# A change to a kernel

A Trainium2 kernel in raw Bass. Each change is traced through the code before it is run; then its result is given, and at the end why.

## The inputs

From the reference program:

~~~python
D_MODEL = 1024
BATCH = 1
SEQ = 512
DEPTH = 2
CHUNK = 64
N_MIXERS = 3
Q_BLOCK = 128
EPS = 1e-6
ROPE_THETA = 10000.0
NEG = -1e30
H_A = 16
DH_A = 64
H_IDX = 8
D_IDX = 64
D_IDX_ROPE = 32
TOPK_MAX = 256
T5_BUCKETS = 32
T5_MAX_DIST = 128
A_IN = 3 * H_A * DH_A + H_IDX * D_IDX + D_IDX + H_IDX
H_B = 16
Q_LORA = 256
KV_LORA = 128
QK_NOPE = 64
QK_ROPE = 32
V_DIM = 64
B_DOWN = Q_LORA + KV_LORA + QK_ROPE
H_C = 16
DH_C = 64
LEFT_CHUNKS = 8
REL_MAX_PAST = 128
REL_SPAN = REL_MAX_PAST + CHUNK
D_FF = 2816
CONV_W = 3
N_A = (DEPTH + 2) // N_MIXERS
N_B = (DEPTH + 1) // N_MIXERS
N_C = DEPTH // N_MIXERS
kernel_name = 'hybrid_chunk_causal_dsa_mla_band_convffn'
_drawn_inputs = setup_inputs
def setup_inputs(seed: int = 0) -> dict:
    key = jax.random.key(seed)
    ks = iter(jax.random.split(key, 32))
    f32 = jnp.float32
    def dense(shape, fan_in):
        return jax.random.normal(next(ks), shape, f32) * fan_in ** -0.5
    def gain(shape):
        return 1.0 + 0.05 * jax.random.normal(next(ks), shape, f32)
    def small(shape, s):
        return s * jax.random.normal(next(ks), shape, f32)
    return {
        'x': jax.random.normal(next(ks), (BATCH, SEQ, D_MODEL), f32),
        'norm_mix': gain((DEPTH, D_MODEL)),
        'norm_ffn': gain((DEPTH, D_MODEL)),
        't5_bias': small((T5_BUCKETS, H_A), 0.5),
        'a_w_in': dense((N_A, D_MODEL, A_IN), D_MODEL),
        'a_q_norm': gain((N_A, DH_A)),
        'a_k_norm': gain((N_A, DH_A)),
        'a_kidx_norm': gain((N_A, D_IDX)),
        'a_w_out': dense((N_A, H_A * DH_A, D_MODEL), H_A * DH_A),
        'b_w_down': dense((N_B, D_MODEL, B_DOWN), D_MODEL),
        'b_q_a_norm': gain((N_B, Q_LORA)),
        'b_kv_a_norm': gain((N_B, KV_LORA)),
        'b_w_uq': dense((N_B, Q_LORA, H_B * (QK_NOPE + QK_ROPE)), Q_LORA),
        'b_w_ukv': dense((N_B, KV_LORA, H_B * (QK_NOPE + V_DIM)), KV_LORA),
        'b_q_norm': gain((N_B, QK_NOPE + QK_ROPE)),
        'b_k_norm': gain((N_B, QK_NOPE + QK_ROPE)),
        'b_w_out': dense((N_B, H_B * V_DIM, D_MODEL), H_B * V_DIM),
        'c_w_in': dense((N_C, D_MODEL, 3 * H_C * DH_C), D_MODEL),
        'c_q_norm': gain((N_C, DH_C)),
        'c_k_norm': gain((N_C, DH_C)),
        'c_rel_bias': small((N_C, H_C, REL_SPAN), 0.5),
        'c_w_out': dense((N_C, H_C * DH_C, D_MODEL), H_C * DH_C),
        'f_w_up': dense((DEPTH, D_MODEL, 2 * D_FF), D_MODEL),
        'f_conv_w': dense((DEPTH, CONV_W, 2 * D_FF), CONV_W),
        'f_conv_b': small((DEPTH, 2 * D_FF), 0.01),
        'f_w_down': dense((DEPTH, D_FF, D_MODEL), D_FF),
    }
def setup_inputs(seed=0):
    import zlib
    import numpy as np
    out = dict(_drawn_inputs(seed))
    spreads = {}
    factors = {'a_q_norm': 5.39,
     'a_k_norm': 5.29,
     'b_q_a_norm': 8.0,
     'b_kv_a_norm': 5.328,
     'b_q_norm': 8.0,
     'b_k_norm': 8.0,
     'f_conv_b': 5.37}
    for name, (base, spread) in spreads.items():
        noise = np.random.default_rng([zlib.crc32(name.encode()), seed]).standard_normal(out[name].shape)
        drawn = base * np.exp(spread * noise) if base else spread * noise
        out[name] = __import__('jax').numpy.asarray(drawn.astype(out[name].dtype))
    for name, factor in factors.items():
        out[name] = (out[name] * factor).astype(out[name].dtype)
    return out
~~~

## The kernel

This version passes the check below. Parts that the changes do not touch are left out, as marked.

~~~python
from contextlib import ExitStack
import numpy as np
import concourse.bass as bass
from concourse import mybir
F32 = mybir.dt.float32
F32R = mybir.dt.float32r
BF16 = mybir.dt.bfloat16
ALU = mybir.AluOpType
ACT = mybir.ActivationFunctionType
AX = mybir.AxisListType.X
P = 128
S = 512
D = 1024
KD = D // P
T = S // P
# ... lines 16 to 22 left out
H = 16
DH = 64
PAIRS = H // 2
H_IDX = 8
D_IDX = 64
ROT = 32
HALF = ROT // 2
TOPK = min(256, S // 4)
A_QI = 3 * D
A_KI = A_QI + H_IDX * D_IDX
A_SMALL = D_IDX + H_IDX
A_IN = A_KI + A_SMALL
Q_LORA = 256
KV_LORA = 128
B_DOWN = Q_LORA + KV_LORA + ROT
DB = DH + ROT
# ... lines 39 to 43 left out
SLOT = 2048
BLOCK_N = [128 * (b + 1) for b in range(T)]
ROW = sum(BLOCK_N)
UNITS = 3 * PAIRS
U_PARTS = (((1, 0, 256), (0, 256, 128)), ((2, 0, 384),), ((3, 0, 512),))
# ... lines 49 to 56 left out
SUMS_BANK = (4, 0, 4, 0)
# ... lines 58 to 61 left out
U_A = 0
U_AOUT = U_A + 16
U_UP = [U_AOUT + KD, 0]
U_DOWN = [U_UP[0] + 2 * UP_STEPS, 0]
U_B = U_DOWN[0] + FT
U_BOUT = U_B + 6
# ... lines 68 to 70 left out
A_CHUNKS = [(A_KI, A_SMALL, "ki"), (A_QI, 512, "qi"), (0, 512, "q"), (512, 512, "q"),
            (D, 512, "k"), (D + 512, 512, "k"), (2 * D, 512, "v"), (2 * D + 512, 512, "v")]
# ... lines 73 to 76 left out
QI_FROM = 1
# ... lines 78 to 82 left out
def rows_done(c, t):
    return T * (c - 1) + t + 1 - QI_FROM
def unit_words(u):
# ... lines 86 to 91 left out
    if u < U_B:
        return D
    if u < U_BOUT:
        return (4 * B_DOWN, 4 * B_DOWN, QW, QW, D, D)[u - U_B]
# ... lines 96 to 105 stand in the diff
    i, j = u // 3, u % 3
    return i + 1 if out_by_scalar(u, e) else 5 * i + 2 * j + e + 1
class Chain:
    def __init__(self, eng, sem):
        self.eng, self.sem, self.count = eng, sem, 0
# ... lines 111 to 114 left out
def hybrid_layers_kernel(nc, xt, vectors, t5_bias, a_in_wide, a_in_small, a_w_out, b_w_down, b_w_uq,
# ... lines 116 to 118 left out
    with ExitStack() as ctx:
        def sb(name, shape, dt=F32, scope=ctx):
            return scope.enter_context(nc.sbuf_tensor(name, shape, dt))
        def sem(name):
            return ctx.enter_context(nc.semaphore(name))
        xT = sb("xT", [P, KD, S])
        raw = sb("raw", [P, 2, SLOT])
        w_hi = sb("w_hi", [P, 2, SLOT], F32R)
        w_lo = sb("w_lo", [P, 2, SLOT], F32R)
# ... lines 128 to 143 left out
        ident = con[:, 0:P]
# ... lines 145 to 151 left out
        rstd = sb("rstd", [P, T])
# ... lines 153 to 164 left out
        rope_tmp = sb("rope_tmp", [P, 2, H * HALF])
        sb("pad_level", [P, 112])
        with ExitStack() as scope:
            h_hi = sb("h_hi", [P, KD, S], F32R, scope)
            h_lo = sb("h_lo", [P, KD, S], F32R, scope)
        with ExitStack() as scope:
            tok96 = sb("tok96", [P, 3, QW], F32, scope)
# ... lines 172 to 177 stand in the diff
        sb("pad_h0", [P, S])
        probs2 = sb("probs2", [P, 2, S])
        toep_a1, toep_b0 = sb("toep_a1", [P, S]), sb("toep_b0", [P, S])
        probs = [probs0, probs1, probs2, probs3]
        probsT = [sb(f"probsT{j}", [P, 2, S]) for j in range(2)]
        toep = [[rope_tmp[:].rearrange("p a n -> p (a n)"), toep_a1], [toep_b0, toep_b1]]
        with ExitStack() as scope:
            qT = sb("qT", [P, 16, S], F32, scope)
        a_hi = sb("a_hi", [P, 2, S], F32R)
        a_lo = sb("a_lo", [P, 2, S], F32R)
        u_in = sb("u_in", [P, 4, S + 4])
        cv = sb("cv", [P, 4, S])
        rbc = sb("rbc", [P, S])
        diag = sb("diag", [P, T, P])
        sb("pad_q", [P, 16 * S - (4 * S + 4 * (S + 4) + 4 * S + 2 * S)])
        ps = ctx.enter_context(nc.psum_tensor("ps", [P, 8, 512], F32))
# ... lines 194 to 213 left out
        SC_AT = {1: 0, 2: 256, 3: 640}
        w_raw = [sem("w_raw0"), sem("w_raw1")]
        w_first, w_first_hi, w_first_lo = sem("w_first"), sem("w_first_hi"), sem("w_first_lo")
        w_hi_upper, w_lo_upper = sem("w_hi_upper"), sem("w_lo_upper")
        w_hi_done = sem("w_hi_done")
        w_lo_done = sem("w_lo_done")
# ... lines 220 to 238 left out
        pa_half = sem("pa_half")
        pa_done = sem("pa_done")
# ... lines 241 to 249 left out
        v_free = sem("v_free")
        ki_rot = sem("ki_rot")
        tp_done = sem("tp_done")
        tp_out = sem("tp_out")
# ... lines 254 to 263 left out
        pt_act = [sem(f"pt_act{n}") for n in range(2)]
# ... lines 265 to 270 stand in the diff
        r_used = [sem(f"r_used{n}") for n in range(4)]
        r_done = [sem(f"r_done{n}") for n in range(4)]
# ... lines 273 to 297 left out
        a_out_v = a_w_out[0].rearrange("(k p) n -> k p n", p=P)
# ... lines 299 to 303 left out
        def _(sp):
            def load(u, src, dst=None, k=None):
                s = u % 2 if k is None else k
                if not isinstance(u, int) or u >= 2:
                    sp.wait_ge(w_lo_done, u - 1)
                sp.dma_start(dst if dst is not None else raw[:, s, :], src).then_inc(w_raw[s], 16)
# ... lines 310 to 323 left out
            for c in range(2, len(A_CHUNKS)):
                for s in range(2):
                    load(U_A + 2 * c + s, a_in_wide[c - 1, s])
                if c == 2:
                    sp.wait_ge(rows_sb, 2)
                    sp.dma_start(bias_rows, bias_sb).then_inc(bias_out, 16)
                if c == 3:
# ... lines 331 to 353 stand in the diff
                        load(U_UP[l] + 2 * i + s, f_up[l, i, s], raw[:, s, :], s)
                with sp.Fori(0, FT // 2) as i:
                    for s in range(2):
                        load(U_DOWN[l] + 2 * i + s, down_v[l][2 * i + s], raw[:, s, 0:D], s)
# ... lines 358 to 373 left out
        def _(pool):
# ... lines 375 to 411 left out
            def normed(n, u):
                slot = u % 4
                for e in range(2):
                    if e == 0:
                        pool.wait_ge(r_ok[n], u + 1)
                    for p, (b, at, w) in enumerate(U_PARTS[u % 3]):
                        x = probs[slot][:, e, at:at + w]
                        ins = pool.tensor_scalar(x, x, inv_sum[:, slot, e, p:p + 1], 1.0, ALU.mult, ALU.mult)
                    ins.then_inc(p_ok[n], 1)
            for u in range(POOL_LO[0], POOL_LO[1]):
                pool.wait_ge(w_hi_done, u + 1)
                pool.wait_ge(w_lo_done, u)
                s = u % 2
                pool.tensor_tensor(w_lo[:, s, :], raw[:, s, :], w_hi[:, s, :].bitcast(F32), ALU.subtract)\
# ... lines 426 to 454 left out
        def _(sc):
            chain = Chain(sc, act_seq)
            def hi(u, free=None, n=None, k=None):
                s = u % 2 if k is None else k
                n = unit_words(u) if n is None else n
                sc.wait_ge(w_raw[s], 8 * (u - s) + 16)
                if free is not None:
                    sc.wait_ge(*free)
                sc.activation(w_hi[:, s, 0:n], raw[:, s, 0:n], ACT.Copy).then_inc(w_hi_done, 1)
# ... lines 464 to 516 left out
            def turned_out(kind, half, t):
# ... lines 518 to 526 left out
                elif kind == "q":
                    sc.activation(qT[:, 4 * half:4 * half + 4, cols], bank, ACT.Identity,
                                  scale=q_scale[:, 0:1]).then_inc(tp_out, 1)
                else:
                    sc.activation(act[:, 8 + 4 * half:12 + 4 * half, cols], bank, ACT.Copy)\
                        .then_inc(tp_out, 1)
            def exps(n, u, e):
                slot = u % 4
                sc.wait_ge(l_ok[n], 2 * u + e + 1)
                for p, (b, at, w) in enumerate(U_PARTS[u % 3]):
                    x = probs[slot][:, e, at:at + w]
# ... lines 538 to 556 stand in the diff
                        chain.then_wait(sc.activation(ki_sq, ki_raw[:, t, 0:D_IDX], ACT.Square,
                                                      scale=rstd[:, t:t + 1], accum_out=small[:, t, 0:1]))
                        sc.activation(small[:, t, 1:2], small[:, t, 0:1], ACT.Sqrt, bias=eps[:, 0:1],
                                      scale=1.0 / D_IDX).then_inc(ki_root, 1)
                if c == 2:
                    turned_out("ki", 0, 0)
                for t in token_tiles(kind):
                    if kind == "qi":
                        sc.wait_ge(pa_done, rows_done(c, t))
                        sc.activation(qi_tok[0][:, t, :], ps[:, t, 0:n], ACT.Identity,
                                      scale=rstd[:, t:t + 1]).then_inc(qi_raw, 1)
                    elif kind in "qk":
# ... lines 569 to 582 stand in the diff
                        if b == 2:
                            hi(U_A + 2 * c + 3, (pa_done, rows_done(c, T - 1)))
# ... lines 585 to 590 left out
                            ixn += 1
# ... lines 592 to 627 stand in the diff
                    sc.activation(w_hi[:, 0, D:D + half], raw[:, 0, D:D + half], ACT.Copy).then_inc(w_hi_upper, 1)
                    order = ORDER[n_next]
                    for j, k in enumerate(order):
# ... lines 631 to 769 left out
        def _(dve):
            chain = Chain(dve, dve_seq)
            def lo(u, n=None, k=None):
                if isinstance(u, int):
                    if POOL_LO[0] <= u < POOL_LO[1]:
                        return
                    if u == POOL_LO[1]:
                        dve.wait_ge(w_lo_done, u)
                s = u % 2 if k is None else k
                n = unit_words(u) if n is None else n
                dve.wait_ge(w_hi_done, u + 1)
                dve.tensor_tensor(w_lo[:, s, 0:n], raw[:, s, 0:n], w_hi[:, s, 0:n].bitcast(F32), ALU.subtract)\
                    .then_inc(w_lo_done, 1)
# ... lines 783 to 833 left out
            def logits(n, u):
                i, slot = u // 3, u % 4
                for e in range(2):
                    if n == 0 and u % 3 == 0:
                        dve.wait_ge(toep_in[i % 2][e], 16 * (i // 2 + 1))
                    add = toep[i % 2][e] if n == 0 else corner
                    dve.wait_ge(s_ok[n], 2 * u + e + 1)
                    for p, (b, at, w) in enumerate(U_PARTS[u % 3]):
                        dve.nop(nofuse=True)
                        ins = dve.tensor_tensor_reduce(probs[slot][:, e, at:at + w],
                                                       ps[:, score_bank(u, e), at:at + w], add[:, S - w:S],
                                                       -1.0, BIG, ALU.add, ALU.min,
                                                       neg_max[:, slot, e, p:p + 1])
                    ins.then_inc(l_ok[n], 1)
            def inverse_sums(n, u):
                slot, parts = u % 4, len(U_PARTS[u % 3])
                dve.wait_ge(e_ok[n], 2 * u + 2)
                dve.reciprocal(inv_sum[:, slot, :, 0:parts], sums[:, slot, :, 0:parts]).then_inc(r_ok[n], 1)
# ... lines 852 to 854 left out
            for c, (c0, n, kind) in list(enumerate(A_CHUNKS))[1:]:
# ... lines 856 to 862 stand in the diff
                    chain.then_wait(dve.memset(mask[:, MASK_AT[0]:MASK_AT[0] + P], 0.0))
                    dve.memset(mask[0:CHUNK, MASK_AT[0] + CHUNK:MASK_AT[0] + P], NEG).then_inc(keep_ok, 1)
                    for t in range(T):
                        dve.wait_ge(ki_root, t + 1)
                        chain.then_wait(dve.reciprocal(small[:, t, 2:3], small[:, t, 1:2]))
                        chain.then_wait(dve.tensor_tensor(small[:, t, 3:4], small[:, t, 2:3], rstd[:, t:t + 1],
                                                          ALU.mult))
                        dve.scalar_tensor_tensor(ki_tok[:, t, 0:D_IDX], ki_raw[:, t, 0:D_IDX], small[:, t, 3:4],
# ... lines 871 to 876 stand in the diff
                        rotate_queries(t)
                    elif kind in "qk":
# ... lines 879 to 888 left out
                        dve.scalar_tensor_tensor(qi_tok[c % 2][:, t, :].rearrange("p (h d) -> p h d", d=DH),
                                                 ps[:, t, :].rearrange("p (h d) -> p h d", d=DH),
                                                 rstd[:, t:t + 1],
                                                 hf[:, 0, 0:8].unsqueeze(2).to_broadcast([P, 8, DH]),
                                                 ALU.mult, ALU.mult).then_inc(pa_free, 1)
                    among = TOPK_AMONG.get(c, 0)
# ... lines 895 to 907 stand in the diff
                        at, w = SC_AT[b], BLOCK_N[b]
                        for h in range(H_IDX):
# ... lines 910 to 914 left out
                            else:
                                dve.wait_ge(ix_acc, ixn)
                                dve.scalar_tensor_tensor(score[:, at:at + w], relu[ixn % 3][:, 0:w],
                                                         wi[:, b, h:h + 1], score[:, at:at + w],
                                                         ALU.mult, ALU.add).then_inc(ix_acc, 1)
                            ixn += 1
                        dve.wait_ge(ix_acc, ixn)
                        chain.then_wait(dve.memset(score[0:CHUNK, at + w - CHUNK:at + w], SCORE_OUT))
# ... lines 923 to 954 stand in the diff
                    dve.wait_ge(w_hi_upper, n + 1)
                    dve.tensor_tensor(w_lo[:, 0, D:D + half], raw[:, 0, D:D + half],
                                      w_hi[:, 0, D:D + half].bitcast(F32), ALU.subtract).then_inc(w_lo_upper, 1)
# ... lines 958 to 1117 left out
        def _(pe):
# ... lines 1119 to 1140 left out
            def scores(n, u):
                i, j = u // 3, u % 3
                if u >= 2:
                    pe.wait_ge(l_ok[n], 2 * (u - 2) + 2)
                if n == 0:
                    if i == 0:
                        pe.wait_ge(keep_ok, 2 + j)
                    for e in range(2):
                        pe.matmul(ps[:, score_bank(u, e), 0:U_COLS[j]], ident16[:],
                                  mask[:, U_MASK[j]:U_MASK[j] + U_COLS[j]], start=True, stop=False)
                    for b, at, w in U_PARTS[j]:
                        for e in range(2):
                            part, rows = slice(e * DH, (e + 1) * DH), slice(b * P, (b + 1) * P)
                            ins = pe.matmul(ps[:, score_bank(u, e), at:at + w], qT[part, i, rows],
                                            act[part, 8 + i, 0:w], start=False,
                                            stop=at + w == U_COLS[j])
                            if at + w == U_COLS[j]:
                                ins.then_inc(s_ok[n], 1)
                else:
                    if j == 0 and i == 2:
                        pe.wait_ge(k_ev_act, 2 * T)
                    if j == 0 and i == 4:
                        pe.wait_ge(k_ev_dve, 2 * T)
                    for e in range(2):
                        for b, at, w in U_PARTS[j]:
                            ins = pe.matmul(ps[:, score_bank(u, e), at:at + w],
                                            qT[0:DB, 2 * i + e, b * P:(b + 1) * P],
                                            act[0:DB, 8 + 2 * i + e, 0:w], start=True, stop=True)
                        ins.then_inc(s_ok[n], 1)
            def rows(c, s, t, tiles):
# ... lines 1171 to 1179 stand in the diff
                    pe.wait_ge(ix_relu, 2 * (p - 1))
                for n in (2 * p, 2 * p + 1):
                    h = n % H_IDX
# ... lines 1183 to 1189 stand in the diff
                        pe.wait_ge(w_first_lo, 1)
                        for t in token_tiles(kind):
                            rows(c, s, t, (0, 1))
                    pe.wait_ge(w_lo_done, U_A + 2 * c + s + 1)
# ... lines 1194 to 1200 left out
                    for t in range(T):
                        if s == 0 and c == 2 and t >= QI_FROM:
# ... lines 1203 to 1210 stand in the diff
                                if beside != 3:
                                    index_pair(p)
                                ins = rows(c, s, t, (kk,))
# ... lines 1214 to 1221 left out
                        if c == 1 and s == 0 and t == 0:
                            pe.wait_ge(ki_out, 1)
                            pe.wait_ge(c_in, 16 * 2)
                            for j in range(T):
                                ins = pe.transpose(ps[:, 7, j * P:j * P + A_SMALL],
                                                   a_sq[0:A_SMALL, j * P:(j + 1) * P],
                                                   ident[0:A_SMALL, 0:A_SMALL])
# ... lines 1229 to 1241 stand in the diff
                            pe.wait_ge(qi_rot, 2 * (t + 1 - QI_FROM))
# ... lines 1243 to 1253 left out
                        for p in range(4):
# ... lines 1255 to 1276 stand in the diff
                    pe.wait_ge(pt_dve[n], outs_before(u, 0))
                else:
                    pe.wait_ge(pt_dve[n], outs_before(u, 1))
                if j == 0 and i:
                    pe.wait_ge(o_out[n], i)
                for c, (b, kb) in enumerate(MIX_AT[j]):
                    for e in range(2):
                        h = 2 * i + e
                        ins = pe.matmul(ps[e * DH:(e + 1) * DH, 7, b * P:(b + 1) * P],
                                        v[:, kb, h * DH:(h + 1) * DH], probsT[u % 2][:, e, c * P:(c + 1) * P],
                                        start=kb == 0, stop=kb == b)
                if j == 2:
                    ins.then_inc(o_ok[n], 1)
            def tile_product(d, b, start, stop):
# ... lines 1291 to 1306 stand in the diff
                        mix(n, s - 1)
                    if s == UNITS - 2:
                        early_rows(2 * n, 0)
# ... lines 1310 to 1315 stand in the diff
                        pe.wait_ge(w_lo_done, u0 + 2 * i + b + 1)
                        pe.wait_ge(r_lo[n], 2 * i + b + 1)
                        for d in range(KD) if n % 2 or not first else (4, 5, 6, 7):
                            if first and b == 0 and n % 2 == 0 and d == 4:
                                pe.wait_ge(pt_act[n // 2], PAIRS)
                                pe.wait_ge(pt_dve[n // 2], 5 * PAIRS)
                            if first and b == 0 and n % 2 == 0 and d == 7:
                                pe.wait_ge(o_out[n // 2], PAIRS)
                            if first and b == 0 and d == 4 and n % 2:
# ... lines 1325 to 1343 stand in the diff
                    s, part = q // 2, q % 2
                    if part == 0:
                        pe.wait_ge(w_lo_done, U_UP[l] + 2 * i + s + 1)
# ... lines 1347 to 1476 left out
def product3(pe, dst, s_hi, s_lo, m_hi, m_lo, start, stop):
    pe.matmul(dst, s_hi, m_hi, start=start, stop=False)
    pe.matmul(dst, s_hi, m_lo, start=False, stop=False)
    return pe.matmul(dst, s_lo, m_hi, start=False, stop=stop)
# ... lines 1481 to 1533 left out
~~~

## The check

Each version is built for the chip and then run in the instruction-level simulator with its race detector on. The run must end, and the outputs must be finite and agree with the reference within bounds. A version can fail by a data race, a semaphore race, a deadlock, NaN or inf, wrong values, a read of memory that it has not written, or a refusal by the build. The simulator fills memory that was never written with NaN and refuses most reads of bytes that still belong to an earlier tile.

## Change 1, to the kernel above

~~~diff
--- before.py
+++ after.py
@@ -96,10 +96,16 @@
     if u < U_UP[1]:
         return D
     return SLOT if u < U_DOWN[1] else D
+def out_place(k):
+    return ((0, 0), (0, D), (1, 0), (1, D), (0, 0), (1, 0), (0, 0), (1, 0))[k]
 def score_bank(u, e):
     return 2 * (u % 2) + e
-def turn_bank(u, e):
-    return 4 + (2 * u + e) % 3
+def turn_bank(n, u, e):
+    return 4 + ((2 * u + e) % 3 if n else e)
+FILL_BANK = 6
+EARLY_TILES = 2
+FILL_AT = 12
+V_LAST = len(A_CHUNKS) - 1
 def out_by_scalar(u, e):
     return u % 3 == 2 and e == 1
 def outs_before(u, e):
@@ -172,6 +178,9 @@
             b_sq = sb("b_sq", [P, 4, 384], F32, scope)
             kv_hi = sb("kv_hi", [P, D], F32R, scope)
             kv_lo = sb("kv_lo", [P, D], F32R, scope)
+        with ExitStack() as scope:
+            part_hi = sb("part_hi", [P, EARLY_TILES, S], F32R, scope)
+            part_lo = sb("part_lo", [P, EARLY_TILES, S], F32R, scope)
         probs0, probs1 = sb("probs0", [P, 2, S]), sb("probs1", [P, 2, S])
         probs3 = sb("probs3", [P, 2, S])
         toep_b1 = sb("toep_b1", [P, S])
@@ -265,6 +274,8 @@
         pt_dve = [sem(f"pt_dve{n}") for n in range(2)]
         o_ok = [sem(f"o_ok{n}") for n in range(2)]
         o_out = [sem(f"o_out{n}") for n in range(2)]
+        part_hi_ok, part_lo_ok = sem("part_hi_ok"), sem("part_lo_ok")
+        part_mm, part_out = sem("part_mm"), sem("part_out")
         toep_in = [[sem(f"toep_in{p}{e}") for e in range(2)] for p in range(2)]
         r_hi = [sem(f"r_hi{n}") for n in range(4)]
         r_lo = [sem(f"r_lo{n}") for n in range(4)]
@@ -331,23 +342,24 @@
                     sp.wait_ge(bias_out, 16)
                     sp.dma_start(bias_tiles, bass.AP(bias_rows.tensor, P - 1, [[640, H], [-1, P], [1, S]]))\
                       .then_inc(bias_out, 16)
-            for k in range(2):
-                load(U_AOUT + k, a_out_v[k], raw[:, k, 0:D])
             def load_toep(i, e):
                 sp.dma_start(toep[i % 2][e][:, :], bias_tiles[2 * i + e]).then_inc(toep_in[i % 2][e], 16)
+            def load_out(k):
+                s, at = out_place(k)
+                load(U_AOUT + k, a_out_v[k], raw[:, s, at:at + D])
             sp.wait_ge(bias_out, 32)
-            sp.wait_ge(pa_half, len(A_CHUNKS))
-            load_toep(0, 0)
-            load_toep(0, 1)
-            load_toep(1, 0)
-            sp.wait_ge(pa_done, rows_done(len(A_CHUNKS) - 1, T - 1))
-            load_toep(1, 1)
+            sp.wait_ge(pa_half, V_LAST)
+            for i in range(2):
+                for e in range(2):
+                    load_toep(i, e)
+            load_out(0)
+            load_out(1)
             for i in range(2, PAIRS):
                 for e in range(2):
                     sp.wait_ge(l_ok[0], 6 * (i - 2) + 5 + e)
                     load_toep(i, e)
             for k in range(2, KD):
-                load(U_AOUT + k, a_out_v[k], raw[:, k % 2, 0:D])
+                load_out(k)
             def load_ffn(l):
                 with sp.Fori(0, UP_STEPS) as i:
                     for s in range(2):
@@ -538,19 +550,29 @@
                     ins = sc.activation(x, x, ACT.Exp, bias=neg_max[:, slot, e, p:p + 1], scale=-1.0,
                                         accum_out=sums[:, slot, e, p:p + 1])
                 ins.then_inc(e_ok[n], 1)
+            def last_values(t):
+                sc.wait_ge(pa_done, rows_done(V_LAST, t))
+                sc.activation(v[:, t, 512:1024], ps[:, FILL_BANK + (t == 1), :], ACT.Identity,
+                              scale=rstd[:, t:t + 1]).then_inc(v_free, 1)
             ixn = 0
             for c, (c0, n, kind) in list(enumerate(A_CHUNKS))[1:]:
                 if c == 2:
                     for t in token_tiles("qi"):
                         turned_out("qi", 0, t)
-                hi(U_A + 2 * c + 2, (pa_half, c + 1))
+                if c < V_LAST:
+                    hi(U_A + 2 * c + 2, (pa_half, c + 1))
                 if c == 1:
                     root_of_mean(0)
                     sc.wait_ge(rstd_ok, 1)
-                if c == len(A_CHUNKS) - 1:
+                if c == V_LAST:
                     table(ACT.Exp)
                     exps(0, 0, 0)
                     exps(0, 0, 1)
+                    last_values(0)
+                    exps(0, 1, 0)
+                    exps(0, 1, 1)
+                    last_values(1)
+                    break
                 if c == 1:
                     for t in range(T):
                         sc.wait_ge(ki_out, 2)
@@ -569,14 +591,11 @@
                         square(t, n, c)
                     else:
                         sc.wait_ge(pa_done, rows_done(c, t))
-                        bank = t if c == 6 else 4 + t
-                        sc.activation(v[:, t, (c - 6) * 512:(c - 5) * 512], ps[:, bank, :], ACT.Identity,
+                        sc.activation(v[:, t, 0:512], ps[:, t, :], ACT.Identity,
                                       scale=rstd[:, t:t + 1]).then_inc(v_free, 1)
-                        if c == len(A_CHUNKS) - 1 and t < 2:
-                            exps(0, 1, t)
                     if 3 <= c <= 6:
                         turned_out(A_CHUNKS[c - 1][2], (c - 1) % 2, t)
-                if c not in (2, len(A_CHUNKS) - 1):
+                if c != 2:
                     hi(U_A + 2 * c + 3, (pa_done, rows_done(c, T - 1)))
                 if c == 2:
                     for b in range(1, T):
@@ -592,36 +611,63 @@
             def turned_probs(n, u, e):
                 sc.wait_ge(t_ok[n], 2 * u + e + 1)
                 w = U_COLS[u % 3]
-                sc.activation(probsT[u % 2][:, e, 0:w], ps[:, turn_bank(u, e), 0:w], ACT.Copy)\
+                sc.activation(probsT[u % 2][:, e, 0:w], ps[:, turn_bank(n, u, e), 0:w], ACT.Copy)\
                     .then_inc(pt_act[n], 1)
             def pair_out(n, i):
                 sc.wait_ge(o_ok[n], i + 1)
                 sc.activation(act[:, i, :], ps[:, 7, :], ACT.Copy).then_inc(o_out[n], 1)
             def act_hi(n, kk, b, first):
                 if not first:
-                    sc.wait_ge(r_used[n], kk - 1)
+                    sc.wait_ge(r_used[n], kk - 1 - (0 if n else EARLY_TILES))
                 sc.activation(a_hi[:, b, :], act[:, kk, :], ACT.Copy).then_inc(r_hi[n], 1)
+            def out_hi(k, free=None):
+                s, at = out_place(k)
+                sc.wait_ge(w_raw[k % 2], 8 * (U_AOUT + k - k % 2) + 16)
+                if free is not None:
+                    sc.wait_ge(*free)
+                sc.activation(w_hi[:, s, at:at + D], raw[:, s, at:at + D], ACT.Copy).then_inc(w_hi_done, 1)
             def attention(n):
                 for s in range(UNITS):
                     if s >= 4 and s % 3 == 1:
                         pair_out(n, s // 3 - 1)
-                    if s == UNITS - 4:
+                    if n == 0:
+                        if FILL_AT - 2 <= s < FILL_AT - 2 + EARLY_TILES:
+                            kk = s - (FILL_AT - 2)
+                            out_hi(kk, (pa_done, rows_done(V_LAST, T - 1)))
+                            sc.activation(part_hi[:, kk, :], act[:, kk, :], ACT.Copy).then_inc(part_hi_ok, 1)
+                        if s in (FILL_AT + 1, FILL_AT + 3):
+                            out_hi(2 + s // 2 - FILL_AT // 2)
+                        if s in (UNITS - 5, UNITS - 4):
+                            act_hi(0, s - UNITS + 7, s % 2 == 0, True)
+                        if s == UNITS - 2:
+                            out_hi(4, (part_mm, KD))
+                    elif s == UNITS - 4:
                         act_hi(2 * n, 0, 0, True)
                     if s + 2 < UNITS:
                         exps(n, s + 2, 0)
-                    if s == UNITS - 2:
-                        hi((U_AOUT, U_BOUT)[n] + 1)
+                    if n and s == UNITS - 2:
+                        hi(U_BOUT + 1)
                         act_hi(2 * n, 1, 1, True)
                     if out_by_scalar(s, 1):
                         turned_probs(n, s, 1)
                     if s + 2 < UNITS:
                         exps(n, s + 2, 1)
+                    if n == 0 and s in (4, 9):
+                        last_values(2 + s // 5)
                 pair_out(n, PAIRS - 1)
             def onto_residual(n, u0, tiles, n_next, gain_at, nxt):
-                with sc.Fori(0, tiles // 2 - 1) as i:
-                    for b in range(2):
-                        hi(u0 + 2 * i + b + 2, (r_used[n], 2 * i + b + 1), D, b)
-                        act_hi(n, 2 * i + b + 2, b, False)
+                if n == 0:
+                    act_hi(0, 4, 0, False)
+                    out_hi(5, (r_used[0], 1))
+                    act_hi(0, 5, 1, False)
+                    for k in (6, 7):
+                        out_hi(k, (r_used[0], k - 3))
+                        act_hi(0, k, k % 2, False)
+                else:
+                    with sc.Fori(0, tiles // 2 - 1) as i:
+                        for b in range(2):
+                            hi(u0 + 2 * i + b + 2, (r_used[n], 2 * i + b + 1), D, b)
+                            act_hi(n, 2 * i + b + 2, b, False)
                 if n_next < 4:
                     half = unit_words(nxt) // 2
                     sc.wait_ge(w_raw[0], 8 * nxt + 16)
@@ -856,7 +902,8 @@
                 for r in range(TOPK_BEFORE.get(c, 0)):
                     topk_round(topk_done + r)
                 topk_done += TOPK_BEFORE.get(c, 0)
-                lo(U_A + 2 * c + 2)
+                if c < V_LAST:
+                    lo(U_A + 2 * c + 2)
                 if c == 1:
                     token_rstd(0)
                     dve.tensor_copy(ident16[:], ident)
@@ -871,6 +918,12 @@
                                                  g_kidx, ALU.mult, ALU.mult)
                         dve.tensor_scalar(wi[:, t, :], ki_raw[:, t, D_IDX:A_SMALL], rstd[:, t:t + 1],
                                           (D_IDX * H_IDX) ** -0.5, ALU.mult, ALU.mult).then_inc(pa_free, 1)
+                if c == V_LAST:
+                    logits(0, 0)
+                    logits(0, 1)
+                    inverse_sums(0, 0)
+                    logits(0, 2)
+                    break
                 for t in token_tiles(kind):
                     if kind == "qi":
                         dve.wait_ge(qi_raw, t + 1 - QI_FROM)
@@ -895,13 +948,7 @@
                     for r in range(among * t // T, among * (t + 1) // T):
                         topk_round(topk_done + r)
                 topk_done += TOPK_AMONG.get(c, 0)
-                if c == len(A_CHUNKS) - 1:
-                    logits(0, 0)
-                    logits(0, 1)
-                    inverse_sums(0, 0)
-                    logits(0, 2)
-                else:
-                    lo(U_A + 2 * c + 3)
+                lo(U_A + 2 * c + 3)
                 if c == 2:
                     dve.wait_ge(pa_free, T)
                     for b in range(1, T):
@@ -923,32 +970,66 @@
             def turned_probs(n, u, e):
                 dve.wait_ge(t_ok[n], 2 * u + e + 1)
                 w = U_COLS[u % 3]
-                dve.tensor_copy(probsT[u % 2][:, e, 0:w], ps[:, turn_bank(u, e), 0:w]).then_inc(pt_dve[n], 1)
+                dve.tensor_copy(probsT[u % 2][:, e, 0:w], ps[:, turn_bank(n, u, e), 0:w]).then_inc(pt_dve[n], 1)
             def act_lo(n, kk, b):
-                dve.wait_ge(r_hi[n], kk + 1)
+                dve.wait_ge(r_hi[n], kk + 1 - (0 if n else EARLY_TILES))
                 dve.tensor_tensor(a_lo[:, b, :], act[:, kk, :], a_hi[:, b, :].bitcast(F32), ALU.subtract)\
                     .then_inc(r_lo[n], 1)
+            def out_lo(k):
+                s, at = out_place(k)
+                if k == 0:
+                    dve.wait_ge(w_lo_done, U_AOUT)
+                dve.wait_ge(w_hi_done, U_AOUT + k + 1)
+                dve.tensor_tensor(w_lo[:, s, at:at + D], raw[:, s, at:at + D], w_hi[:, s, at:at + D].bitcast(F32),
+                                  ALU.subtract).then_inc(w_lo_done, 1)
             def attention(n):
                 for s in range(UNITS):
                     if s + 1 < UNITS:
                         inverse_sums(n, s + 1)
-                    if s == UNITS - 3:
-                        act_lo(2 * n, 0, 0)
+                    if n == 0 and s in (UNITS - 4, UNITS - 3):
+                        act_lo(0, s - UNITS + 6, s % 2)
+                    if n == 1 and s == UNITS - 3:
+                        act_lo(2, 0, 0)
                     for e in range(2):
                         if not out_by_scalar(s, e):
                             turned_probs(n, s, e)
+                    if n == 0 and FILL_AT < s <= FILL_AT + KD:
+                        d = s - FILL_AT - 1
+                        dve.wait_ge(part_mm, d + 1)
+                        dve.tensor_tensor(xT[:, d, :], xT[:, d, :], ps[:, FILL_BANK, :], ALU.add)\
+                            .then_inc(part_out, 1)
                     if s + 3 < UNITS:
                         logits(n, s + 3)
-                    if n == 1 and s == UNITS - 4:
+                    if n == 0:
+                        if FILL_AT - 2 <= s < FILL_AT - 2 + EARLY_TILES:
+                            kk = s - (FILL_AT - 2)
+                            out_lo(kk)
+                            dve.wait_ge(part_hi_ok, kk + 1)
+                            dve.tensor_tensor(part_lo[:, kk, :], act[:, kk, :], part_hi[:, kk, :].bitcast(F32),
+                                              ALU.subtract).then_inc(part_lo_ok, 1)
+                        if s in (FILL_AT + 1, FILL_AT + 3):
+                            out_lo(2 + s // 2 - FILL_AT // 2)
+                        if s == UNITS - 2:
+                            out_lo(4)
+                    elif s == UNITS - 4:
                         lo(U_BOUT)
-                    if s == UNITS - 2:
-                        lo((U_AOUT, U_BOUT)[n] + 1)
+                    elif s == UNITS - 2:
+                        lo(U_BOUT + 1)
                         act_lo(2 * n, 1, 1)
             def onto_residual(n, u0, tiles, n_next, gain_at, nxt):
-                with dve.Fori(0, tiles // 2 - 1) as i:
-                    for b in range(2):
-                        lo(u0 + 2 * i + b + 2, D, b)
-                        act_lo(n, 2 * i + b + 2, b)
+                if n == 0:
+                    act_lo(0, 4, 0)
+                    out_lo(5)
+                    act_lo(0, 5, 1)
+                    for k in (6, 7):
+                        out_lo(k)
+                        act_lo(0, k, k % 2)
+                    dve.wait_ge(part_out, KD)
+                else:
+                    with dve.Fori(0, tiles // 2 - 1) as i:
+                        for b in range(2):
+                            lo(u0 + 2 * i + b + 2, D, b)
+                            act_lo(n, 2 * i + b + 2, b)
                 order = ORDER[n_next]
                 if n_next < 4:
                     half = unit_words(nxt) // 2
@@ -1171,9 +1252,17 @@
                 for kk in tiles:
                     k = 4 * s + kk
                     cols, tok = slice(kk * 512, (kk + 1) * 512), slice(t * P, (t + 1) * P)
-                    ins = product3(pe, ps[:, t if c < 7 else 4 + t, :], h_hi[:, k, tok], h_lo[:, k, tok],
+                    ins = product3(pe, ps[:, t, :], h_hi[:, k, tok], h_lo[:, k, tok],
                                    w_hi[:, s, cols], w_lo[:, s, cols], k == 0, k == KD - 1)
                 return ins
+            def last_values(t, tiles):
+                for k in tiles:
+                    s, kk = divmod(k, 4)
+                    cols, tok = slice(kk * 512, (kk + 1) * 512), slice(t * P, (t + 1) * P)
+                    ins = product3(pe, ps[:, FILL_BANK + (t == 1), :], h_hi[:, k, tok], h_lo[:, k, tok],
+                                   w_hi[:, s, cols], w_lo[:, s, cols], k == 0, k == KD - 1)
+                    if k == KD - 1:
+                        ins.then_inc(pa_done, 1)
             def index_pair(p):
                 b = 1 + p // (H_IDX // 2)
                 if p >= 2:
@@ -1183,7 +1272,7 @@
                     r = D_IDX * (h % 2)
                     pe.matmul(ps[:, 4 + n % 4, 0:BLOCK_N[b]], qiT[r:r + D_IDX, h // 2, b * P:(b + 1) * P],
                               kiT[r:r + D_IDX, 0:BLOCK_N[b]], start=True, stop=True).then_inc(ix_mm, 1)
-            for c, (c0, n, kind) in list(enumerate(A_CHUNKS))[1:]:
+            for c, (c0, n, kind) in list(enumerate(A_CHUNKS))[1:V_LAST]:
                 for s in range(2):
                     split = c == 1 and s == 0
                     if split:
@@ -1203,8 +1292,6 @@
                             pe.wait_ge(qi_raw, t + 1 - QI_FROM)
                         elif s == 0 and 3 <= c <= 6:
                             pe.wait_ge(pa_free, 4 * (c - 2) + t + 1)
-                        elif s == 0 and c == 7:
-                            pe.wait_ge(tp_out, 4 * T + 1 - QI_FROM + t + 1)
                         if c == 3 and s == 0:
                             for kk in range(4):
                                 p, beside = divmod(3 * (4 * t + kk), 4)
@@ -1229,13 +1316,6 @@
                             ins.then_inc(ki_mm, 1)
                         if c == 1 and s == 1 and t == T - 2:
                             token_sums(0)
-                        if c == 7 and s == 0 and t == T - 1:
-                            pe.wait_ge(tp_out, 5 * T + 1 - QI_FROM)
-                            pe.wait_ge(v_free, T)
-                            scores(0, 0)
-                            scores(0, 1)
-                        if c == 7 and s == 1 and t == 2:
-                            scores(0, 2)
                         if c == 2 and s == 0:
                             if t < QI_FROM:
                                 continue
@@ -1255,22 +1335,33 @@
                             ins = pe.transpose(ps[:, 4 + t, p * P:(p + 1) * P], src[:, t, p * P:(p + 1) * P],
                                                ident)
                         ins.then_inc(tp_done, 1)
+            pe.wait_ge(w_lo_done, U_A + 2 * V_LAST + 1)
+            for t in range(2):
+                pe.wait_ge(tp_out, 4 * T + 1 - QI_FROM + t + 3)
+                last_values(t, range(0, 4))
+            pe.wait_ge(v_free, T)
+            scores(0, 0)
+            scores(0, 1)
+            pe.wait_ge(w_lo_done, U_AOUT)
+            last_values(0, range(4, KD))
+            scores(0, 2)
+            last_values(1, range(4, KD))
             def turn(n, u):
                 slot = u % 4
                 for e in range(2):
-                    if n == 0 and u < 2:
-                        pe.wait_ge(v_free, min(2 * T, T + 2 * u + e + 1))
-                    if 2 * u + e >= 3:
-                        before = divmod(2 * u + e - 3, 2)
+                    if 2 * u + e >= (3 if n else 2):
+                        before = divmod(2 * u + e - 3, 2) if n else (u - 1, e)
                         pe.wait_ge((pt_act if out_by_scalar(*before) else pt_dve)[n], outs_before(*before))
                     pe.wait_ge(p_ok[n], 2 * u + e + 1)
                     for c in range(U_COLS[u % 3] // P):
-                        ins = pe.transpose(ps[:, turn_bank(u, e), c * P:(c + 1) * P],
+                        ins = pe.transpose(ps[:, turn_bank(n, u, e), c * P:(c + 1) * P],
                                            probs[slot][:, e, c * P:(c + 1) * P], ident)
                     ins.then_inc(t_ok[n], 1)
             def mix(n, u):
                 i, j = u // 3, u % 3
                 if u == 0 and n == 0:
+                    pe.wait_ge(v_free, T + 2)
+                if u == UNITS // 2 and n == 0:
                     pe.wait_ge(v_free, 2 * T)
                 if j == 2:
                     pe.wait_ge(pt_act[n], outs_before(u, 1))
@@ -1291,16 +1382,42 @@
                 cols = slice(d * P, (d + 1) * P)
                 return product3(pe, ps[:, d, :], w_hi[:, b, cols], w_lo[:, b, cols], a_hi[:, b, :],
                                 a_lo[:, b, :], start, stop)
+            def out_product(k, d, start, stop):
+                s, at = out_place(k)
+                cols = slice(at + d * P, at + (d + 1) * P)
+                return product3(pe, ps[:, d, :], w_hi[:, s, cols], w_lo[:, s, cols], a_hi[:, k % 2, :],
+                                a_lo[:, k % 2, :], start, stop)
+            def part_product(d):
+                pe.wait_ge(w_lo_done, U_AOUT + EARLY_TILES)
+                pe.wait_ge(part_lo_ok, EARLY_TILES)
+                if d:
+                    pe.wait_ge(part_out, d)
+                for k in range(EARLY_TILES):
+                    s, at = out_place(k)
+                    cols = slice(at + d * P, at + (d + 1) * P)
+                    ins = product3(pe, ps[:, FILL_BANK, :], w_hi[:, s, cols], w_lo[:, s, cols], part_hi[:, k, :],
+                                   part_lo[:, k, :], k == 0, k == EARLY_TILES - 1)
+                ins.then_inc(part_mm, 1)
             def early_rows(n, b):
                 if b == 0:
                     pe.wait_ge(l_ok[n // 2], 2 * UNITS)
-                pe.wait_ge(w_lo_done, (U_AOUT, U_BOUT)[n // 2] + b + 1)
+                pe.wait_ge(w_lo_done, (U_AOUT + EARLY_TILES, U_BOUT)[n // 2] + b + 1)
                 pe.wait_ge(r_lo[n], b + 1)
                 for d in range(4):
-                    tile_product(d, b, b == 0, False)
+                    if n == 0:
+                        out_product(EARLY_TILES + b, d, b == 0, False)
+                    else:
+                        tile_product(d, b, b == 0, False)
             def attention(n):
                 for s in range(UNITS):
                     turn(n, s)
+                    if n == 0 and s < 10:
+                        t, j = 2 + s // 5, s % 5
+                        if j == 0:
+                            pe.wait_ge(v_free, T + (1, 3)[t - 2])
+                        last_values(t, ((0, 1), (2,), (3, 4), (5,), (6, 7))[j])
+                    if n == 0 and FILL_AT <= s < FILL_AT + KD:
+                        part_product(s - FILL_AT)
                     if s + 3 < UNITS:
                         scores(n, s + 3)
                     if s:
@@ -1310,6 +1427,21 @@
                     if s == UNITS - 1:
                         early_rows(2 * n, 1)
                 mix(n, UNITS - 1)
+            def out_rows():
+                for k in range(EARLY_TILES, KD - 2):
+                    early = k < EARLY_TILES + 2
+                    if not early:
+                        pe.wait_ge(w_lo_done, U_AOUT + k + 1)
+                        pe.wait_ge(r_lo[0], k + 1 - EARLY_TILES)
+                    for d in (4, 5, 6, 7) if early else range(KD):
+                        if k == EARLY_TILES and d == 4:
+                            pe.wait_ge(pt_act[0], PAIRS)
+                            pe.wait_ge(pt_dve[0], 5 * PAIRS)
+                            pe.wait_ge(part_out, KD)
+                        if k == EARLY_TILES and d == 7:
+                            pe.wait_ge(o_out[0], PAIRS)
+                        ins = out_product(k, d, k == EARLY_TILES, False)
+                    ins.then_inc(r_used[0], 1)
             def onto_residual(n, u0, tiles):
                 def rows(i, first=False):
                     for b in range(2):
@@ -1325,19 +1457,25 @@
                                 pe.wait_ge(f_in[n // 2], 2 * FT)
                             ins = tile_product(d, b, first and b == 0, False)
                         ins.then_inc(r_used[n], 1)
-                rows(0, first=True)
-                with pe.Fori(1, tiles // 2 - 1) as i:
-                    rows(i)
+                if n == 0:
+                    out_rows()
+                else:
+                    rows(0, first=True)
+                    with pe.Fori(1, tiles // 2 - 1) as i:
+                        rows(i)
+                skipped = 0 if n else EARLY_TILES
+                product = (lambda d, b, *ends: tile_product(d, b, *ends)) if n else \
+                    (lambda d, b, *ends: out_product(KD - 2 + b, d, *ends))
                 pe.wait_ge(w_lo_done, u0 + tiles - 1)
-                pe.wait_ge(r_lo[n], tiles - 1)
+                pe.wait_ge(r_lo[n], tiles - 1 - skipped)
                 for d in ORDER[n + 1][:AHEAD]:
-                    tile_product(d, 0, False, False)
+                    product(d, 0, False, False)
                 pe.wait_ge(w_lo_done, u0 + tiles)
-                pe.wait_ge(r_lo[n], tiles)
+                pe.wait_ge(r_lo[n], tiles - skipped)
                 for j, d in enumerate(ORDER[n + 1]):
                     if j >= AHEAD:
-                        tile_product(d, 0, False, False)
-                    tile_product(d, 1, False, True).then_inc(r_done[n], 1)
+                        product(d, 0, False, False)
+                    product(d, 1, False, True).then_inc(r_done[n], 1)
             def feed_forward(l):
                 n = 2 * l + 1
                 def channels(i, q, first):
~~~

### Trace

Step 1. The hunks in order.
- Helpers: `out_place`, `turn_bank(n, u, e)` (n=0 uses banks 4 and 5), `FILL_BANK`=6, `EARLY_TILES`=2, `FILL_AT`=12, `V_LAST`=7.
- SBUF: `part_hi` and `part_lo`, each [P,2,512], in a new scope between the `tok96` scope and `probs0`.
- Semaphores: `part_hi_ok`, `part_lo_ok`, `part_mm`, `part_out`.
- SP: all four toeplitz loads after `pa_half` >= 7; `load_out` with new raw places.
- ACT: `last_values` evacuates banks 6 and 7 to `v`; `out_hi`, part splits, shifted `act_hi`; an unrolled n=0 residual.
- DVE: `lo` skipped at c=7, logits moved before a `break`, `out_lo`, part accumulation into `xT`, shifted `act_lo`.
- PE: the chunk loop stops at c=6; chunk 7 becomes `last_values`, partly run inside attention trips 0 to 9; `part_product` in trips 12 to 19; `out_rows`.

Step 2. Counts of `pa_done`. Chunk 1 gives 4, chunk 2 gives 3 (t=0 skipped), chunks 3 to 6 give 16, so 23. `rows_done(7, t)` is 24+t, and `last_values` increments once at k=7 for each of t=0,1,2,3, giving 24 to 27. The counts agree.

Step 3. Do the first fills reach banks 6 and 7 while the last turned keys are still there? The wait is `4 * T + 1 - QI_FROM + t + 3`, which is 19 for t=0 and 20 for t=1. The total `tp_out` is 1+3+16=20, and bank 6 holds turn t=2, the 19th. Bank 7 holds the 20th. The `pe.wait_ge(tp_out, ...)` line closes it.

Step 4. Raw and weight places. `load` of unit 16+k waits `w_lo_done` >= 15+k. k=4 to (0,0) waits 19, so units 16, 17 and 18 are split, k=0 included. k=5 to (1,0) waits 20, past k=2 (unit 18). k=6 waits 21, past k=4 (unit 20); k=7 waits 22, past k=5. On the split side, `out_hi(0)` and `out_hi(1)` wait `pa_done` 27, `out_hi(4)` waits `part_mm` 8, `out_hi(5)` waits `r_used[0]` 1 (k=2 used), k=6 waits 3 (k=4 used), and k=7 waits 4 (k=5 used). `out_lo` follows each through `w_hi_done`. These places hold.

Step 5. What lies at the addresses of `h_hi` and `h_lo`? Each is [P,8,512], 4096 words, in a scope that closes. The `tok96` scope opens at the same level and closes too, then the new part scope, then `probs0` and the rest are allocated. The sum after the scopes is probs0 1024 + probs1 1024 + probs3 1024 + toep_b1 512 + `pad_h0` 512 = 4096 words, exactly `h_hi`. Next come probs2 1024 + toep_a1 512 + toep_b0 512 + probsT 2048 = 4096, exactly `h_lo`. `pad_q` levels the space over `qT` in the same way, which shows that closed scopes are reused. No line between these allocations is left out.

So, by k tile: probs0 is h_hi[0:2], probs1 is h_hi[2:4], probs3 is h_hi[4:6], toep_b1 is h_hi[6]; probs2 is h_lo[0:2], toep_a1 is h_lo[2], toep_b0 is h_lo[3], probsT is h_lo[4:8].

Step 6. Does the removed code fit that map? It waited `pa_half` 8 (first half of chunk 7 done, k 0 to 3) before toep_a1 and toep_b0, and `pa_done` for chunk 7 in full before `load_toep(1, 1)`, which writes h_hi[6]. It issued `scores(0, 0)` only after every k 0 to 3 row of chunk 7. The old waits are just those that the overlay needs.

Step 7. New SP code: `sp.wait_ge(pa_half, V_LAST)`, then a loop over i and e of `load_toep`. By `hi(U_A + 2 * c + 2, (pa_half, c + 1))`, `pa_half` = 7 means that the first half of chunk 6 is done. PE still has chunk 6 with s=1 to run, whose `rows` read `h_hi[:, k, tok]` for k 4 to 7, k=6 included. All of chunk 7 remains, with k=2 and 3 of `h_lo` and k=6 of `h_hi`.

Is there another wait between? `load_toep` has only `.then_inc(toep_in...)`, and the earlier `bias_out` waits concern the bias rows. SP then starts DMAs onto h_lo[2], h_lo[3] and h_hi[6]. PE's `last_values(0, range(0, 4))` waits `w_lo_done` and `tp_out`, neither tied to `toep_in`. So the DMA writes and the PE reads are unordered on every schedule. The Trainium skill's architecture overview states that engines run independently and meet only through semaphores. That is a data race.

Step 8. Does the attention overlap meet the same bytes? `scores(0, 0)` follows only the first-half fills of t=0 and t=1. DVE `logits(0, 0)` then writes probs0 over h_hi[0:2]. In trip 0 PE issues `last_values(2, (0, 1))`, which reads h_hi[0:2] for tokens 256 to 383: logits or probabilities stand there. `logits(0, 3)` writes probs3 over h_hi[4:6] before trip 2 reads k=3 and 4 for t=2. Even where turns order these accesses, the last value columns of t=2 and t=3 would be wrong.

Step 9. The part buffers: `part_hi` is 1024 words at the same base, so it covers probs0, and `part_lo` covers probs1. ACT writes part_hi in trips 10 and 11 and PE reads it until trip 19, while `slot = u % 4` keeps putting units 12, 16 and 20 into probs0. `logits(0, 12)` is issued by DVE in trip 9, so its exponentials and part_hi meet in the same bytes. This is a second collision, ending in wrong sums if not in a race.

Step 10. Remaining places, briefly. `act_hi(0, ..., s % 2 == 0, True)` gives b False for kk=2 and True for kk=3, the intended slots 0 and 1. a_hi and a_lo lie over qT[0:4], last read by unit 11, well before trip 19. Bank 6 passes from t=0 to t=2 through `v_free` >= 5 and to t=3 through `v_free` >= 7. `part_product(0)` comes after fill t=3, and its wait on `part_lo_ok` follows ACT's evacuation, because `last_values(3)` at trip 9 precedes the trip 10 splits on ACT. For d > 0 `part_out` >= d guards the bank.

Step 11. Weighing. The semaphore counts and weight places hold. The storage does not: chunk 7 now lives on into attention, while its `h` bytes are those of probs and the toeplitz rows. The first to be met is the toeplitz DMA of step 7, freed by the lowered `pa_half` wait, against the reads of `h_hi` and `h_lo` by chunks 6 and 7. It is certain on every schedule, since no semaphore joins the two. The collisions of steps 8 and 9 would come after. The forecast is a data race.

Verdict before the run: it fails with a data race (chance of passing: 4 in 100).

### Result

The version failed with a data race.

~~~text
RaceCondition: Single-core race (core 0)
WRITE(toep_b1) without proper synchronization with prior op READ(h_hi) which is PE instruction #650, but this WRITE is only synchronized with PE instructions through #626. The current op is SDMA packets on HWDGE queue of SP (qSPDynamicHW) engines 0,1,2,3,4,5,6,7,8,9,10,11,12,13,14,15 (#31 on engine 0).
Prior Instruction I-5019 :  PE Matmult out=[dt.float32@ps_set+512:[[4096, 128], [1, 512]]] in=[dt.float32r@w_lo_set+3072:[[4096, 128], [1, 512]], dt.float32r@h_hi_set+3200:[[4096, 128], [1, 128]]] start_tensor_calc=False stop_tensor_calc=False tile_size=(128, 128) tile_position=(0, 0) 
Current Instruction I-101 :  SP DMACopy out=[dt.float32@toep_b1_set:[[512, 128], [1, 512]]] in=[dt.float32@bias_tiles_set+196608:[[512, 128], [1, 512]]] queue=qSPDynamicHW mode=Copy oob_is_err=True cce_op=AluOpType.bypass single_packet=False ant_dge_precooked=True  update:S[toep_in11]+=16
~~~

## Trying a fix

Step 7 found it: SP's `toep_b1` load I-101, released by `pa_half` 7, overwrites `h_hi[6]`, read by PE I-5019. Steps 8 and 9 need values finished and parts moved to `a_hi`/`a_lo`. Separately, `load_out(2)` behind `l_ok` 36 would deadlock trip 13.

~~~diff
--- before.py
+++ after.py
@@ -179,7 +179,4 @@
             kv_hi = sb("kv_hi", [P, D], F32R, scope)
             kv_lo = sb("kv_lo", [P, D], F32R, scope)
-        with ExitStack() as scope:
-            part_hi = sb("part_hi", [P, EARLY_TILES, S], F32R, scope)
-            part_lo = sb("part_lo", [P, EARLY_TILES, S], F32R, scope)
         probs0, probs1 = sb("probs0", [P, 2, S]), sb("probs1", [P, 2, S])
         probs3 = sb("probs3", [P, 2, S])
@@ -195,4 +192,5 @@
         a_hi = sb("a_hi", [P, 2, S], F32R)
         a_lo = sb("a_lo", [P, 2, S], F32R)
+        part_hi, part_lo = a_hi, a_lo
         u_in = sb("u_in", [P, 4, S + 4])
         cv = sb("cv", [P, 4, S])
@@ -349,5 +347,5 @@
                 load(U_AOUT + k, a_out_v[k], raw[:, s, at:at + D])
             sp.wait_ge(bias_out, 32)
-            sp.wait_ge(pa_half, V_LAST)
+            sp.wait_ge(pa_done, rows_done(V_LAST, T - 1))
             for i in range(2):
                 for e in range(2):
@@ -356,8 +354,11 @@
             load_out(1)
             for i in range(2, PAIRS):
+                if i == PAIRS - 2:
+                    load_out(2)
+                    load_out(3)
                 for e in range(2):
                     sp.wait_ge(l_ok[0], 6 * (i - 2) + 5 + e)
                     load_toep(i, e)
-            for k in range(2, KD):
+            for k in range(4, KD):
                 load_out(k)
             def load_ffn(l):
@@ -567,10 +568,10 @@
                 if c == V_LAST:
                     table(ACT.Exp)
+                    for t in range(T):
+                        last_values(t)
                     exps(0, 0, 0)
                     exps(0, 0, 1)
-                    last_values(0)
                     exps(0, 1, 0)
                     exps(0, 1, 1)
-                    last_values(1)
                     break
                 if c == 1:
@@ -639,4 +640,5 @@
                             out_hi(2 + s // 2 - FILL_AT // 2)
                         if s in (UNITS - 5, UNITS - 4):
+                            sc.wait_ge(part_mm, KD)
                             act_hi(0, s - UNITS + 7, s % 2 == 0, True)
                         if s == UNITS - 2:
@@ -653,6 +655,4 @@
                     if s + 2 < UNITS:
                         exps(n, s + 2, 1)
-                    if n == 0 and s in (4, 9):
-                        last_values(2 + s // 5)
                 pair_out(n, PAIRS - 1)
             def onto_residual(n, u0, tiles, n_next, gain_at, nxt):
@@ -920,4 +920,5 @@
                                           (D_IDX * H_IDX) ** -0.5, ALU.mult, ALU.mult).then_inc(pa_free, 1)
                 if c == V_LAST:
+                    dve.wait_ge(pa_done, rows_done(V_LAST, T - 1))
                     logits(0, 0)
                     logits(0, 1)
@@ -1345,6 +1346,9 @@
             pe.wait_ge(w_lo_done, U_AOUT)
             last_values(0, range(4, KD))
+            last_values(1, range(4, KD))
+            for t in range(2, T):
+                pe.wait_ge(v_free, T + (1, 3)[t - 2])
+                last_values(t, range(KD))
             scores(0, 2)
-            last_values(1, range(4, KD))
             def turn(n, u):
                 slot = u % 4
@@ -1412,9 +1416,4 @@
                 for s in range(UNITS):
                     turn(n, s)
-                    if n == 0 and s < 10:
-                        t, j = 2 + s // 5, s % 5
-                        if j == 0:
-                            pe.wait_ge(v_free, T + (1, 3)[t - 2])
-                        last_values(t, ((0, 1), (2,), (3, 4), (5,), (6, 7))[j])
                     if n == 0 and FILL_AT <= s < FILL_AT + KD:
                         part_product(s - FILL_AT)
~~~

SP and DVE now wait for `pa_done` 27 before touching the `h` bytes. ACT evacuates all four fills first, so PE's `v_free` waits end. Parts take `a_hi`/`a_lo` after unit 11; `part_mm` 8 guards their reuse. Units 18 and 19 load before pair 6's rows. The early output products stay, but value products leave attention. Left-out top-k tables remain the main risk; a pass is more likely than not. Chance of passing: 66 in 100.

The patched version passed the check.

The run confirms the patched whole; no hunk was run alone, and the patched version was not run on a chip. The patch cures the overlay fault. It gives up part of the change: no value product of chunk 7 runs inside attention. The wait before `logits(0, 0)` is later than the old kernel's, which needed only chunk 7's first half there. The early output products stay.

## Why change 1 failed

The deciding rule, from the message and the Trainium skill's architecture page: engines meet only through semaphores, so bytes that another engine reads may be reused only after a wait, direct or through a chain of waits, that covers the last read. The old kernel had the same overlay but waited for all of chunk 7 on `pa_done` before `load_toep(1, 1)`. A chip could compute wrong values too, since the DMA can overwrite a matmul's operand.

The second fault, read from the code, has its own rule: a load must not queue behind a wait that only its consumer's later work can meet.

The trace in hindsight. The forecast was right. Step 7 decided it, on the map of step 5; the result confirms `h_hi[6]`, and its use of `pa_half` fits although its increments are left out.

Step 2 swaps two counts: `rows_done(1, 3)` is 3 and `rows_done(2, 3)` is 7, so chunk 1, the "qi" chunk that skips t=0, gives 3 and chunk 2 gives 4. The sum of 23 is unchanged.

Step 4, "These places hold", and step 11, "The semaphore counts and weight places hold", are false as to progress, though the waits that step 4 counts do guard the overwriting. `load_out(2)` stands after the loop whose last wait is `l_ok[0]` >= 6·5+5+1 = 36, met by `logits(0, 17)` in DVE trip 14. DVE trip 13 runs `out_lo(2)`, which waits for ACT's `out_hi(2)` and that load: a deadlock that the race hid, and that no run showed. The patched version loads k=2 and 3 at `i == PAIRS - 2`.

The collisions of steps 8 and 9 were not reported by a run either. In the patched version the chunk 7 fills end before `logits(0, 0)`, and the part buffers lie in `a_hi` and `a_lo`, whose `qT` tiles are last read by unit 11.

To carry over. When a change lets work read a buffer later, list every allocation that reuses its bytes and recheck each wait that released them. When a load stands behind a loop of waits and its consumer moves earlier, check that none of those waits needs work that comes after the consumer's own wait for the load.
